# A change to a kernel

A Trainium2 kernel in raw Bass. Each change is traced through the code before it is run; then its result is given, and at the end why.

## The inputs

From the reference program:

~~~python
D_MODEL = 1024
BATCH = 1
SEQ = 512
DEPTH = 1
N_META = 16
D_MIX = D_MODEL
GLA_HEADS = 4
GLA_DK = D_MIX // 4 // GLA_HEADS
GLA_DV = D_MIX // 2 // GLA_HEADS
GLA_RANK = 16
GLA_TAU = 16.0
GLA_CHUNK = 64
GLA_PAD = GLA_CHUNK - N_META
SWA_HEADS = 8
SWA_KV_HEADS = 2
SWA_GROUP = SWA_HEADS // SWA_KV_HEADS
SWA_HD = D_MIX // 2 // SWA_HEADS
SWA_WINDOW = 128
SWA_BLOCK = 128
ROPE_DIM = SWA_HD // 4
ROPE_THETA = 500000.0
D_FF = 4 * D_MODEL
EPS = 1e-5
IN_SIZES = (GLA_HEADS * GLA_DK,
            GLA_HEADS * GLA_DK,
            GLA_HEADS * GLA_DV,
            GLA_HEADS * GLA_DV,
            GLA_RANK,
            SWA_HEADS * SWA_HD,
            SWA_KV_HEADS * SWA_HD,
            SWA_KV_HEADS * SWA_HD)
D_IN = sum(IN_SIZES)
CHUNK = 64
Q_BLOCK = 128
EPS_2 = 1e-6
DA_HEADS = 8
DA_HEAD_DIM = 64
DA_WIDTH = DA_HEADS * 2 * DA_HEAD_DIM
ROPE_THETA_2 = 10000.0
ML_HEADS = 4
ML_WIDTH = D_MODEL
ML_HEAD_DIM = ML_WIDTH // ML_HEADS
CONV_WIDTH = 4
D_FF_2 = 2816
def setup_inputs(seed=0):
    out = dict(first_inputs(seed))
    for name, value in second_inputs(seed + 1).items():
        if name != "x":
            out[name + "_2"] = value
    return out
def setup_inputs(seed=0):
    import zlib
    import numpy as np
    out = dict(_drawn_inputs(seed))
    spreads = {}
    factors = {'norm_mix_w': 2.874,
     'gla_norm_w': 5.855,
     'sinks': 64.0,
     'norm_ff_w': 3.049,
     'lambda_q1_2': 23.524,
     'lambda_k1_2': 64.0,
     'lambda_q2_2': 4.304,
     'lambda_k2_2': 2.802,
     'g_subln_2': 4.623,
     'conv_b_2': 8.0,
     'ml_skip_2': 8.0,
     'g_mlnorm_2': 7.05,
     'g_ff2_2': 3.032}
    for name, (base, spread) in spreads.items():
        noise = np.random.default_rng([zlib.crc32(name.encode()), seed]).standard_normal(out[name].shape)
        drawn = base * np.exp(spread * noise) if base else spread * noise
        out[name] = __import__('jax').numpy.asarray(drawn.astype(out[name].dtype))
    for name, factor in factors.items():
        out[name] = (out[name] * factor).astype(out[name].dtype)
    return out
~~~

## The kernel

This version passes the check below. Parts that the changes do not touch are left out, as marked.

~~~python
from contextlib import ExitStack
import numpy as np
import concourse.bass as bass
from concourse import mybir
F32 = mybir.dt.float32
F32R = mybir.dt.float32r
I32 = mybir.dt.int32
ALU = mybir.AluOpType
ACT = mybir.ActivationFunctionType
AX = mybir.AxisListType
P = 128
T = 512
META = 16
D = 1024
KT = D // P
# ... lines 16 to 24 left out
AH, AHD = 8, 64
# ... lines 26 to 38 left out
META_AFTER = {0: (0, 1), 2: (1, 2), 6: (5, 2), 13: (12, 2), 15: (14, 2)}
# ... lines 40 to 44 left out
SIDE = [("ga", 5 * D + P * j) for j in range(8)] + [("gb", 6 * D + P * j) for j in range(8)] + \
# ... lines 46 to 54 left out
C_FFA = C_FF1 + 4 * G_FF1
G_FF2 = DFF2 // (2 * P)
C_IN2 = C_FFA + 6 * G_FF2
C_SIDE = C_IN2 + len(IN2)
C_QKV = C_SIDE + len(SIDE)
# ... lines 60 to 62 left out
C_FFB = C_OUT2 + KT
# ... lines 64 to 103 left out
def build(nc, t, out):
    ctx = ExitStack()
    with ctx:
# ... lines 107 to 110 left out
        bank = [ctx.enter_context(nc.psum_tensor(f"bank{b}", [P, T], F32)) for b in range(8)]
# ... lines 112 to 129 left out
        ones = sb("ones", [P, P])
# ... lines 131 to 157 left out
        chunk_hi, chunk_lo, chunk_done = sem("chunk_hi"), sem("chunk_lo"), sem("chunk_done")
# ... lines 159 to 161 left out
        acc_done, H_added = sem("acc_done"), sem("H_added")
        S = {}
        def s(name):
            if name not in S:
                S[name] = sem(name)
            return S[name]
# ... lines 168 to 174 left out
        def cols(w, c0, n=P):
            return w[:, c0:c0 + n].rearrange("(k p) n -> p k n", p=P)
        def source(c):
            if c < C_OUT1:
                name, c0 = IN1[c]
# ... lines 180 to 207 left out
        H_base = {}
# ... lines 209 to 225 left out
        sq_own = [tl(k) for k in (18, 19, 24, 25, 26, 40, 41, 42)]
        own_sums, own_rstd = tl(31), tl(40)
# ... lines 228 to 294 left out
        A, B, E = tiles(0, 8), tiles(8, 8), tiles(32, 8)
        C = tl(16, 8).rearrange("p (b v) -> p b v", b=NB)
        Ct = tiles(16, 8)
# ... lines 298 to 303 left out
        amT = [tl(30).rearrange("p (b q) -> p b q", b=NB), tl(31).rearrange("p (b q) -> p b q", b=NB)]
# ... lines 305 to 308 left out
        after = sb("after", [P, P])
# ... lines 310 to 341 left out
        def _(sp):
# ... lines 343 to 354 left out
            def load_ffn(c0, i, static, steps):
                for j, src in enumerate(steps):
# ... lines 357 to 361 left out
                    sp.dma_start(dst, src).then_inc(landed[(static + j) % STAGES], 16)
# ... lines 363 to 402 left out
        def wait_landed(eng, c, static):
# ... lines 404 to 406 left out
            else:
                i, per, base = c
                eng.wait_ge(landed[st], i * (16 * per // STAGES) + ((base // STAGES + 1) * 16 + extra[st]))
        @block.scalar
        def _(act):
            link = Link(act, s("act_link"))
            A_ = nc.scalar.activation
            def hi(c, static=None):
                static = c if static is None else static
                if isinstance(c, int):
                    if c >= CHUNKS:
                        return
                    if c >= SPLITS:
                        act.wait_ge(chunk_done, c - SPLITS + 1)
                else:
                    i, per, base = c
                    act.wait_ge(chunk_done, i * per + (base - SPLITS + 1))
                wait_landed(act, c, static)
                A_(whi[:, static % SPLITS, :], stage[:, static % STAGES, :], ACT.Copy).then_inc(chunk_hi, 1)
            act.dma_start(ident[:, :], t["c_ident"]).then_inc(s("ident_loaded"), 16)
            def split_hi(n, kt, src, shift=0.0):
                if n > 0 and kt == 0:
                    act.wait_ge(chunk_done, split_last[n - 1] + 1)
                if isinstance(shift, float):
                    ins = A_(xhi[:, kt, :], src, ACT.Copy)
                else:
                    ins = A_(xhi[:, kt, :], src, ACT.Identity, bias=shift)
                ins.then_inc(s("x_rounded"), 1)
            def square(k, kt):
                act.wait_ge(H_added, norm_H[k] + kt + 1)
# ... lines 437 to 439 left out
            def norm(k, first=0):
# ... lines 441 to 443 left out
                for kt in range(first, KT):
# ... lines 445 to 447 left out
                    if k == 3:
                        A_(sq_own[kt], H[:, kt, :], ACT.Square).then_inc(s("own_ready"), 1)
# ... lines 450 to 478 left out
            def parameters():
# ... lines 480 to 483 left out
                A_(silu_c, par[:, pcol["c_2"]:pcol["c_2"] + KT], ACT.Silu).then_inc(s("act_once"), 1)
# ... lines 485 to 508 left out
            def fetch_rotated():
# ... lines 510 to 512 left out
                for hb in (0, 64):
                    for x, y in ((0, 8), (8, 0)):
                        act.dma_start(rot[hb + x:hb + x + 8, :, :], sqk[hb + y:hb + y + 8, :, :]).then_inc(s("rot_in"), 16)
                        act.dma_start(skmrot[hb + x:hb + x + 8, :], skm[hb + y:hb + y + 8, :]).then_inc(s("rot_in"), 16)
# ... lines 517 to 528 left out
            def meta_part(dst, c0):
                A_(dst, bank[3][:, c0:c0 + dst.shape[1]], ACT.Copy).then_inc(s("meta_out"), 1)
# ... lines 531 to 559 left out
            for c, (name, c0) in enumerate(IN1):
# ... lines 561 to 586 left out
                act.wait_ge(chunk_done, c + 1)
# ... lines 588 to 592 left out
                elif name == "lr":
                    ins = A_(lrT[:, META:], b[0:RANK, :], ACT.Copy)
                elif name == "gq":
                    ins = A_(gq[:, j, :], b, ACT.Copy, scale=GDK ** -0.5)
                elif name == "gv":
# ... lines 598 to 602 left out
                elif name == "sk":
                    ins = A_(sqk[:, 4, :], b, ACT.Copy)
                elif name == "sv":
                    ins = A_(tl(25), b, ACT.Copy)
                elif name == "sq":
                    ins = A_(sqk[:, j, :], b, ACT.Copy, scale=SHD ** -0.5)
                elif name == "gr":
                    ins = A_(gr[:, j, :], b, ACT.Silu)
# ... lines 611 to 647 left out
            for kt in range(4):
                split_hi(1, kt, mixo[kt])
            sw_mix(3)
            act.wait_ge(s("sw_mix"), NB)
            for kt in range(4, KT):
                split_hi(1, kt, mixo[kt])
# ... lines 654 to 657 left out
            def ffn1_group(g, chunk, last=False):
                hi(*chunk(0))
                for j in range(2):
                    act.wait_ge(chunk_done, 4 * g + (C_FF1 + j + 1))
# ... lines 662 to 667 left out
            HID0 = {"FF1": 0, "FFA": 2 * G_FF1, "FFB": 2 * G_FF1 + 2 * G_FF2}
            def ffn2_group(g, base, hid0, chunk, before_first=None, in_second=None, last=False):
                hi(*chunk(0))
                if before_first is not None:
                    before_first()
                for j in range(2):
                    act.wait_ge(chunk_done, 6 * g + (base + 2 * j + 1))
                    A_(act_t[j], bank[2 * j][:, :], ACT.Silu).then_inc(act_fn, 1)
                    if j == 1 and in_second is not None:
                        in_second()
                    hi(*chunk(1 + 2 * j))
                    act.wait_ge(hid_f32, 2 * g + (hid0 + j + 1))
# ... lines 680 to 684 left out
            ffn1_group(0, lambda j: (C_FF1 + j + AHEAD,))
            with act.Fori(0, (G_FF1 - 1) // 3 - 1) as i:
                for m in range(3):
                    b0 = C_FF1 + 4 + 4 * m + AHEAD
                    ffn1_group(i * 3 + (1 + m), lambda j: ((i, 12, b0 + j), b0 + j))
# ... lines 690 to 699 stand in the diff
                act.wait_ge(s("spread"), STD_NO[2] - 1)
                A_(own_rstd, bank[6][:, :], ACT.Copy).then_inc(s("own_out"), 1)
            ffn2_group(0, C_FFA, HID0["FFA"], lambda j: (C_FFA + j + AHEAD,), own_std, own_spread)
            with act.Fori(0, (G_FF2 - 1) // 2 - 1) as i:
                for m in range(2):
                    b0 = C_FFA + 6 + 6 * m + AHEAD
                    ffn2_group(i * 2 + (1 + m), C_FFA, HID0["FFA"], lambda j: ((i, 12, b0 + j), b0 + j))
            for g in range(G_FF2 - 2, G_FF2):
                ffn2_group(g, C_FFA, HID0["FFA"], lambda j: (C_FFA + 6 * g + j + AHEAD,), last=(g == G_FF2 - 1))
# ... lines 709 to 724 left out
            for n, (name, c0) in enumerate(IN2):
                c, j = C_IN2 + n, c0 // P % 8
# ... lines 727 to 731 left out
                act.wait_ge(chunk_done, c + 1)
# ... lines 733 to 735 left out
                elif name == "k":
# ... lines 737 to 745 left out
            def store_side(n, b):
                if n >= 2:
                    act.wait_ge(s(f"spilled{n % 2}"), 16 * (n // 2))
                if n in XM_AT:
# ... lines 750 to 752 left out
                    else:
                        act.wait_ge(s("conv"), k - 1)
# ... lines 755 to 765 left out
                A_(A[:, 4 * hh:4 * hh + 4, b * P:(b + 1) * P], bank[7][:, :].rearrange("p (h q) -> p h q", h=4), ACT.Copy,
                   scale=sc[:, 63:64]).then_inc(s("ya_out"), 1)
            def mixed_out(i):
                b = i // AH
                act.wait_ge(s("at_t"), i + 1)
# ... lines 771 to 776 stand in the diff
                    b, h = divmod(i, AH)
                    N = (b + 1) * P
                    act.wait_ge(s("at_nm"), i + 1)
                    for c in range(2):
                        p = 2 * (i % 2) + c
                        ins = A_(ex[i % 2][c][:, 0:N], ex[i % 2][c][:, 0:N], ACT.Exp, bias=anm[:, p:p + 1], accum_out=asum[:, p:p + 1])
                    ins.then_inc(s("at_exp"), 1)
                    hi(C_SIDE + i + AHEAD)
# ... lines 785 to 804 stand in the diff
                    for kt in range(KT):
                        split_hi(6, kt, Dt[:, kt, :])
# ... lines 807 to 813 stand in the diff
                            act.wait_ge(chunk_done, c + 1)
                        A_((Ct, B, Dt)[m][:, 4 * pair + q, :], bank[q][:, :], ACT.Copy).then_inc(s("qkv_out"), 1)
                    if c == C_QKV:
                        group_squares(7)
                    if c == C_QKV + 1:
                        group_out(7)
            act.wait_ge(s("ya_out"), 8)
            for kt in range(KT):
                split_hi(7, kt, A[:, kt, :])
# ... lines 823 to 829 left out
            for i in range(8):
# ... lines 831 to 833 left out
                if second:
                    A_(Dv[b].rearrange("p (i v) -> p i v", i=2)[:, :, MHD:MHD + 1], ones[:, 0:2].unsqueeze(2), ACT.Copy)
                A_(heads, bank[i % 4][:, :].rearrange("p (h v) -> p h v", h=2), ACT.Copy).then_inc(s("vt_out"), 1)
            def pa_evac(n):
                hi(C_PA + n + AHEAD)
                act.wait_ge(chunk_done, C_PA + n + 1)
# ... lines 840 to 858 left out
            for h in range(MH):
# ... lines 860 to 868 left out
                if h == MH - 1:
                    act.wait_ge(s("yb_ready"), MH - 1)
                    for kt in range(KT - 2):
                        split_hi(8, kt, E[:, kt, :])
                act.wait_ge(s(f"o_in{h % 2}"), 16 * (h // 2 + 1))
                A_(obuf[h % 2], obuf[h % 2], ACT.Sigmoid)
                for e in range(2):
                    ins = A_(E[:, 2 * h + e, :], E[:, 2 * h + e, :], ACT.Copy, scale=pc("ml_skip_2", 2 * h + e))
# ... lines 877 to 880 left out
            for kt in range(KT - 2, KT):
                split_hi(8, kt, E[:, kt, :])
            act.wait_ge(s("gates_in"), 32)
            for n in range(KT):
                A_(B[:, n, :], B[:, n, :], ACT.Sigmoid)
                A_(Ct[:, n, :], Ct[:, n, :], ACT.Sigmoid).then_inc(s("gates_ready"), 1)
                hi(C_PB + n + AHEAD)
            for kt in range(KT):
                act.wait_ge(s("merged"), kt + 1)
                split_hi(9, kt, A[:, kt, :])
# ... lines 891 to 895 left out
            ffn2_group(0, C_FFB, HID0["FFB"], lambda j: (C_FFB + j + AHEAD,))
            with act.Fori(0, (G_FF2 - 3) // 2) as i:
                for m in range(2):
                    b0 = C_FFB + 6 + 6 * m + AHEAD
                    ffn2_group(i * 2 + (1 + m), C_FFB, HID0["FFB"], lambda j: ((i, 12, b0 + j), b0 + j))
            for g in range(G_FF2 - 2, G_FF2):
                ffn2_group(g, C_FFB, HID0["FFB"], lambda j: (C_FFB + 6 * g + j + AHEAD,))
# ... lines 903 to 914 left out
        def _(pe):
            mm = nc.tensor.matmul
            def three(out, sh, sl, mh, ml, start, stop, **kw):
                mm(out, sh, mh, start=start, stop=False, **kw)
                mm(out, sh, ml, start=False, stop=False, **kw)
                return mm(out, sl, mh, start=False, stop=stop, **kw)
            def by_high(out, sh, sl, mh, start):
                mm(out, sh, mh, start=start, stop=False)
                mm(out, sl, mh, start=False, stop=False)
# ... lines 924 to 931 left out
            def project(c, out, static=None, filling=None, between=None):
                static = c if static is None else static
                wait_split(c)
                for kt in range(KT):
                    if filling is not None:
                        wait_high(filling, kt)
                        by_high(out, *w(static, kt), xhi[:, kt, :], kt == 0)
                        wait_low(filling, kt)
                        ins = mm(out, w(static, kt)[0], xlo[:, kt, :], start=False, stop=(kt == KT - 1))
                        continue
                    if between is not None:
                        between(kt)
                    ins = three(out, *w(static, kt), xhi[:, kt, :], xlo[:, kt, :], kt == 0, kt == KT - 1)
                return ins
            def project_two(c, outs, filling, lag, between=None):
                wait_split(c)
                for kt in range(KT + lag):
                    if kt < KT:
                        wait_high(filling, kt)
                        by_high(outs[0], *w(c, kt), xhi[:, kt, :], kt == 0)
                    if kt == lag:
                        wait_split(c + 1)
                    if lag == 0:
                        by_high(outs[1], *w(c + 1, kt), xhi[:, kt, :], kt == 0)
                    elif kt >= lag:
                        k2 = kt - lag
                        ins = three(outs[1], *w(c + 1, k2), xhi[:, k2, :], xlo[:, k2, :], k2 == 0, k2 == KT - 1)
                        if k2 == KT - 1:
                            ins.then_inc(chunk_done, 1)
                    if kt < KT:
                        wait_low(filling, kt)
                        for n in range(2 if lag == 0 else 1):
                            ins = mm(outs[n], w(c + n, kt)[0], xlo[:, kt, :], start=False, stop=(kt == KT - 1))
                            if kt == KT - 1:
                                ins.then_inc(chunk_done, 1)
                    if between is not None:
                        between(kt)
# ... lines 969 to 990 left out
            def idle_products(n, b=3):
                for _ in range(n):
                    mm(bank[b][:, 0:2 * P], ones[:, :], ones[:, :].unsqueeze(1).to_broadcast([P, 2, P]), start=True, stop=True)
# ... lines 994 to 1058 left out
            def meta_parts(c):
                c0, n = META_AFTER[c]
# ... lines 1061 to 1113 left out
            def state_parts():
                pe.wait_ge(s("act_once"), ONCE["kt_out"])
                for n in (1, 2, 0, 3):
# ... lines 1117 to 1120 left out
                    for j in range(2):
                        k, v = (kdmT[:, j * P:(j + 1) * P], vm) if n == 0 else (kdT[:, n - 1, j * P:(j + 1) * P], gv[:, n - 1, :])
                        ins = mm(bank[4 + n][:, j * 256:(j + 1) * 256], k, v[:, j * 256:(j + 1) * 256], start=True, stop=True)
                ins.then_inc(s("st_done"), 1)
            def linear_out():
                pe.wait_ge(s("st_ready"), 1)
                pe.wait_ge(s("meta_out"), 9)
                for c in range(NB):
                    for j in range(2):
                        mm(bank[4 + c][:, j * 256:(j + 1) * 256], T1[:, j, c * P:(c + 1) * P], state[:, c, j, :],
                           start=(j == 0), stop=False, skip_group_check=True)
                    for h in range(GH):
                        ins = mm(bank[4 + c][:, h * P:(h + 1) * P], AT[:, c, h, :], gv[:, c, h * P:(h + 1) * P],
# ... lines 1134 to 1136 left out
            def sw_score(b, n):
# ... lines 1138 to 1141 left out
                mm(out[:, k0:272], q, keys_w[r0:r0 + 64, at + k0:at + 272], start=True, stop=True).then_inc(s("sw_s"), 1)
# ... lines 1143 to 1171 left out
            for c, (name, c0) in enumerate(IN1):
# ... lines 1173 to 1178 left out
                elif sl + paired >= 3:
# ... lines 1180 to 1182 left out
                else:
                    pairs = {16: lambda kt: sw_pair(0, kt - 1) if kt % 2 else None,
                             18: lambda kt: first_turn(kt // 2) if kt % 2 else None}.get(c)
                    ins = project(c, out, between=pairs) if c else project_turning(c, out)
# ... lines 1187 to 1189 left out
                if c not in DONE_LATER:
                    ins.then_inc(chunk_done, 2 if paired or c - 1 in DONE_LATER else 1)
# ... lines 1192 to 1216 left out
            def sw_values(b):
# ... lines 1218 to 1224 left out
                for kb in ((0, 1, 2) if b else (1, 2)):
                    for g in range(SKV):
# ... lines 1227 to 1229 left out
                        ins = mm(value_bank(b)[64 * g:64 * g + 64, :], v, pt, start=(kb == (0 if b else 1)), stop=(kb == 2))
# ... lines 1231 to 1241 left out
                    sw_turn(b, n)
                sw_values(b)
            idle_products(4, 2)
            for c in range(C_OUT1, C_FF1):
                n = c - C_OUT1
# ... lines 1247 to 1257 stand in the diff
                    if j == 2 and before_third is not None:
                        before_third()
                    if j == 3 and before_fourth is not None:
                        before_fourth()
                    project(c0 + j, bank[j][:, :], static=st + j).then_inc(chunk_done, 1)
                def down(j, x):
                    ins = three(bank[(4 + x) % 8][:, :], *w(st + n1 + j, x), hidhi[:, j, :], hidlo[:, j, :], j == 0, j == 1)
                    if x == KT - 1:
                        ins.then_inc(chunk_done, 1)
                    elif j == 1:
                        ins.then_inc(acc_done, 1)
                if before_down is not None:
                    before_down()
                for j in range(2):
                    pe.wait_ge(hid_rounded, g * 2 + (hid0 + j + 1))
                    wait_split(c0 + n1 + j)
                    for x in range(4):
                        if j == 0 and not first:
                            pe.wait_ge(H_added, g * 8 + (hb - 8 + x + 1))
                        if x:
                            down(j, x)
                            continue
                        out, (sh, sl) = bank[4][:, :], w(st + n1 + j, 0)
                        by_high(out, sh, sl, hidhi[:, j, :], j == 0)
                        pe.wait_ge(hid_ready, g * 2 + (hid0 + j + 1))
                        ins = mm(out, sh, hidlo[:, j, :], start=False, stop=(j == 1))
                        if j == 1:
                            ins.then_inc(acc_done, 1)
                for x in range(4, KT):
                    for j in range(2):
                        down(j, x)
            HID0 = {"FF1": 0, "FFA": 2 * G_FF1, "FFB": 2 * G_FF1 + 2 * G_FF2}
            norm(1, [(s("sw_mix"), NB)])
            idle_products(2)
            spread(1)
            idle_products(3)
            ffn_group(0, C_FF1, 4, H_base["FF1"], 0, True, 2, C_FF1)
            with pe.Fori(0, (G_FF1 - 1) // 3) as i:
                for m in range(3):
                    ffn_group(i * 3 + (1 + m), C_FF1, 4, H_base["FF1"], 0, False, None, C_FF1 + 4 + 4 * m)
            def ada(q0, q1):
                pe.wait_ge(s("ada_acc"), q1 // 8)
                for q in range(q0, q1):
                    g, r = q % 4, q // 4
                    ins = mm(bank[4][32 * g:32 * g + 32, 0:P], comb[:, 31 - r:63 - r], acc_ada[:, q * P:(q + 1) * P],
                             start=(q < q0 + 4), stop=(q >= q1 - 4), skip_group_check=True)
                ins.then_inc(s("col_sums"), 1)
# ... lines 1305 to 1317 stand in the diff
                    ins = mm(bank[7][:, b:b + 1], own_sums[:, b * P:(b + 1) * P], sel1, start=True, stop=True)
                ins.then_inc(s("sq_used"), 1)
            def free_banks():
                pe.wait_ge(s("mods_out"), 1)
# ... lines 1322 to 1333 stand in the diff
                    ffn_group(i * 2 + (1 + m), C_FFA, 6, H_base["FFA"], HID0["FFA"], False, None, C_FFA + 6 + 6 * m)
            pe.wait_ge(H_added, H_base["OUT2"] - 4)
# ... lines 1336 to 1352 stand in the diff
                    project_pair(c, [bank[n % 4], bank[(n + 1) % 4]]).then_inc(chunk_done, 2)
                else:
                    project(c, out).then_inc(chunk_done, 1)
            UNITS = NB * AH
            def scores(i):
# ... lines 1358 to 1362 left out
                for c in range(2):
                    r = slice(64 * c, 64 * c + 64)
                    mm(bank[2 * c + i % 2][:, 0:(b + 1) * P], A[r, h, b * P:(b + 1) * P], B[r, h, 0:(b + 1) * P],
                       start=True, stop=True).then_inc(s("at_s"), 1)
            def turn(i):
                pe.wait_ge(s("am_ready"), i + 1)
                if i:
                    pe.wait_ge(s("amt_out"), i)
                for kb in range(i // AH + 1):
                    ins = nc.tensor.transpose(bank[4][:, kb * P:(kb + 1) * P], am[i % 2][:, kb * P:(kb + 1) * P], ident[:, :])
                ins.then_inc(s("at_t"), 1)
            def av(i):
                b, h = divmod(i, AH)
                pe.wait_ge(s("amt_out"), i + 1)
                if h % 4 == 0 and i:
                    pe.wait_ge(s("oa_out"), i // 4)
                for kb in range(b + 1):
                    ins = mm(bank[5][:, (h % 4) * P:(h % 4 + 1) * P], amT[i % 2][:, kb, :], C[:, kb, h * P:(h + 1) * P],
                             start=(kb == 0), stop=(kb == b))
                ins.then_inc(s("av_done"), 1)
                if h % 4 == 3:
                    pe.wait_ge(s("av_done"), i + 1)
# ... lines 1385 to 1396 left out
            for i in range(UNITS + 1):
                if i < UNITS:
                    if i:
                        pe.wait_ge(s("side_out"), i)
                    project(C_SIDE + i, bank[6][:, :], between=(lambda kt: turn(i - 1) if kt == KT // 2 else None) if i else None).then_inc(chunk_done, 1)
                    if i + 1 < UNITS:
# ... lines 1403 to 1408 left out
                if 1 <= i <= UNITS:
                    av(i - 1)
            def gate_logits(m):
                for i in range(8):
                    rows = 32 * (i % 4)
                    ins = mm(bank[7][rows:rows + 8, :], wif[:, 8 * m + i, :], (Ct, B, Dt)[m][:, i, :],
                             start=(m == 0 and i < 4), stop=(m == 2 and i >= 4), skip_group_check=True)
                return ins
            for k in range(6):
                m, pair = divmod(k, 2)
                c = C_QKV + k
# ... lines 1420 to 1427 stand in the diff
                        col = (2 * (q // 2) + kt) * MHD + e * P
                        ins = three(bank[q][:, :], whi[:, c % SPLITS, col:col + P], wlo[:, c % SPLITS, col:col + P],
                                    xhi[:, 2 * head + kt, :], xlo[:, 2 * head + kt, :], kt == 0, kt == 1)
                    ins.then_inc(chunk_done if q == 3 else s("qkv_done"), 1)
                if k == 1:
# ... lines 1433 to 1442 stand in the diff
            def value_turn(i):
                if i >= 4:
                    pe.wait_ge(s("vt_out"), i - 3)
                for q in range(4):
                    ins = nc.tensor.transpose(bank[i % 4][:, q * P:(q + 1) * P], Dt[:, 4 * (i % 2) + q, (i // 2) * P:(i // 2 + 1) * P], ident[:, :])
# ... lines 1448 to 1451 left out
            for at in range(2):
                ins = mm(bank[6][32 * at:32 * at + MH, :], msel[:, MH * at:MH * at + MH], g32, start=True, stop=True)
# ... lines 1454 to 1463 left out
            def pb_part(n, part):
                wait_split(C_PB + n)
                for kt in part:
                    if n == 0:
# ... lines 1468 to 1470 left out
                        ins = mm(bank[n][:, :], w(C_PB + n, kt)[0], xlo[:, kt, :], start=False, stop=(kt == KT - 1))
                        continue
                    ins = three(bank[n][:, :], *w(C_PB + n, kt), xhi[:, kt, :], xlo[:, kt, :], kt == 0, kt == KT - 1)
                if kt == KT - 1:
                    ins.then_inc(chunk_done, 1)
            def head_scores(h):
                for J in range(NB):
# ... lines 1478 to 1484 left out
                    mm(bank[i % 2][:, 0:N], rows4[:, h, :], R4[J], start=True, stop=False)
                    mm(bank[i % 2][:, 0:P], ident_r[:, :], after_r[:, :], start=False, stop=True).then_inc(s("wexp_in"), 1)
                    if i >= 2:
                        pe.wait_ge(s("pm_ready"), i - 1)
                    for e in range(2):
                        ins = mm(bank[2 + i % 2][:, 0:N], B[:, 2 * h + e, J * P:(J + 1) * P], Ct[:, 2 * h + e, J * P:T],
# ... lines 1491 to 1494 left out
            for h in range(MH):
# ... lines 1496 to 1499 left out
                for I in range(NB):
# ... lines 1501 to 1503 left out
                    for J in range(I + 1):
                        pt = PTm[h % 2][:, offs[J] + (I - J) * P:offs[J] + (I - J + 1) * P]
                        ins = mm(out[:, 0:MHD + 1], pt, Dv[J][:, v_at[h]:v_at[h] + MHD + 1], start=(J == 0), stop=(J == I))
# ... lines 1507 to 1526 left out
            for n in range(3, KT):
                if n >= 4:
                    pe.wait_ge(s("merged"), n - 3)
                project(C_PB + n, bank[n % 4][:, :]).then_inc(chunk_done, 1)
            for n in range(KT):
                pe.wait_ge(s("merged"), KT) if n == 0 else None
                if n >= 4:
                    pe.wait_ge(H_added, H_base["OUT2"] + n - 3)
                project(C_OUT2 + n, bank[n % 4][:, :], filling=9 if n == 0 else None).then_inc(chunk_done, 1)
            norm(5, [])
            idle_products(2)
            spread(5)
            idle_products(3)
            ffn_group(0, C_FFB, 6, H_base["FFB"], HID0["FFB"], True, 10, C_FFB)
            with pe.Fori(0, (G_FF2 - 1) // 2) as i:
                for m in range(2):
                    ffn_group(i * 2 + (1 + m), C_FFB, 6, H_base["FFB"], HID0["FFB"], False, None, C_FFB + 6 + 6 * m)
# ... lines 1544 to 1546 left out
            pe.wait_ge(H_added, norm_H[6] + 4)
# ... lines 1548 to 1553 left out
            pe.wait_ge(H_added, norm_H[6] + KT)
# ... lines 1555 to 1567 left out
        def _(dve):
            V = nc.vector
            link = Link(dve, s("dve_link"))
            def lo(c, static=None):
                static = c if static is None else static
# ... lines 1573 to 1576 left out
                else:
                    i, per, base = c
                    dve.wait_ge(chunk_hi, i * per + (base + 1))
                V.tensor_tensor(wlo[:, static % SPLITS, :], stage[:, static % STAGES, :],
                                whi[:, static % SPLITS, :].bitcast(F32), ALU.subtract).then_inc(chunk_lo, 1)
            def split_lo(n, kt, src, shift=None):
                dve.wait_ge(s("x_rounded"), 8 * n + kt + 1)
                if shift is None:
                    ins = V.tensor_tensor(xlo[:, kt, :], src, xhi[:, kt, :].bitcast(F32), ALU.subtract)
                else:
                    ins = V.scalar_tensor_tensor(out=xlo[:, kt, :], in0=src, scalar=shift, in1=xhi[:, kt, :].bitcast(F32),
                                                 op0=ALU.add, op1=ALU.subtract)
                ins.then_inc(x_ready, 1)
# ... lines 1590 to 1597 left out
            def norm(k, before_use=None, in_loop=None):
                rstd_diag(k)
                if before_use is not None:
                    before_use()
                dve.wait_ge(s("spread"), STD_NO[k] - 1)
                gain = {3: lambda kt: gain23[:, kt:kt + 1], 4: lambda kt: gscale[:, 8 + kt:9 + kt],
                        5: lambda kt: gscale[:, 16 + kt:17 + kt]}.get(k) or (lambda kt: pc(norm_g[k], kt))
# ... lines 1605 to 1611 stand in the diff
                            dve.wait_ge(x_ready, 8 * split_no[k] + kt - 3)
                        V.scalar_tensor_tensor(out=u0[kt % 4], in0=H[:, kt, :], scalar=gain(kt), in1=bank[6][:, :],
                                               op0=ALU.mult, op1=ALU.mult).then_inc(s("u_ready"), 1)
                    if kt:
                        dve.wait_ge(s("u_ready"), 8 * seq + kt)
                        split_lo(split_no[k], kt - 1, u0[(kt - 1) % 4],
                                 None if m is None else mods[:, 8 * m + kt - 1:8 * m + kt])
            V.memset(ones[:, :], 1.0)
# ... lines 1620 to 1694 left out
            def diff(lv):
# ... lines 1696 to 1698 left out
                first, second = halves(bx, n)
                d1, d2 = halves(DE[lv % 2], n)
                r = first[:, :, :, n - 1:n].to_broadcast([P, 2, T // (2 * n), n])
                V.tensor_tensor(d1, r, first, ALU.subtract)
# ... lines 1703 to 1711 left out
            def gate_sums():
# ... lines 1713 to 1718 left out
                for j in range(2):
                    for b in range(NB):
                        V.tensor_tensor_scan(gg[:, j, META + b * P:META + (b + 1) * P], ones[:, :], T1[:, j, b * P:(b + 1) * P],
                                             0.0, ALU.mult, ALU.add)
                    link(V.tensor_tensor_scan(gg[:, j, 0:META], ones[:, 0:META], e1m[:, j, :], 0.0, ALU.mult, ALU.add))
# ... lines 1724 to 1757 left out
            def states():
                dve.wait_ge(s("st_done"), 1)
                for n in range(NB):
                    for j in range(2):
                        for hh in range(2):
                            r, c0 = slice(64 * hh, 64 * hh + 64), 128 * hh
# ... lines 1764 to 1877 left out
            for c in range(C_OUT1, C_FF1):
# ... lines 1879 to 1884 left out
                dve.wait_ge(chunk_done, c + 1)
                V.tensor_tensor(H[:, n, :], H[:, n, :], bank[n % 4][:, :], ALU.add).then_inc(H_added, 1)
            def add_quad(g, base, per, quad, gate, then_norm=None):
                for x in range(4 * quad, 4 * quad + 4):
                    if then_norm is not None and 3 <= x < KT - 1:
                        sum_square(then_norm, x - 2)
                    if x < KT - 1:
                        dve.wait_ge(acc_done, g * 7 + (acc0[base] + x + 1))
                    else:
                        dve.wait_ge(chunk_done, g * per + (base + per))
                    V.scalar_tensor_tensor(out=H[:, x, :], in0=bank[(4 + x) % 8][:, :], scalar=gate(x), in1=H[:, x, :],
                                           op0=ALU.mult, op1=ALU.add).then_inc(H_added, 1)
# ... lines 1897 to 1900 left out
            HID0 = {C_FF1: 0, C_FFA: 2 * G_FF1, C_FFB: 2 * G_FF1 + 2 * G_FF2}
            def ffn_group(g, base, per, gate, chunk, then_norm=None, before_hidden=None, before_adds=None):
                hid0 = HID0[base]
                lo(*chunk(0))
                if before_hidden is not None:
                    before_hidden()
                for j in range(2):
                    dve.wait_ge(act_fn, g * 2 + (hid0 + j + 1))
                    if per == 4:
                        V.scalar_tensor_tensor(out=hid_t[j], in0=bank[j][:, :], scalar=0.0, in1=act_t[j],
                                               op0=ALU.max, op1=ALU.mult).then_inc(hid_f32, 1)
                    else:
                        dve.wait_ge(chunk_done, g * per + (base + 2 * j + 2))
                        V.tensor_tensor(hid_t[j], bank[2 * j + 1][:, :], act_t[j], ALU.mult).then_inc(hid_f32, 1)
                    if per == 4:
                        dve.wait_ge(hid_f32, g * 2 + (hid0 + j + 1))
                    else:
                        lo(*chunk(1 + 2 * j))
                    dve.wait_ge(hid_rounded, g * 2 + (hid0 + j + 1))
                    V.tensor_tensor(hidlo[:, j, :], hid_t[j], hidhi[:, j, :].bitcast(F32), ALU.subtract).then_inc(hid_ready, 1)
                    lo(*chunk(2 + 2 * j if per == 6 else 1 + j))
                if before_adds is not None:
                    before_adds()
                add_quad(g, base, per, 0, gate, then_norm)
                add_quad(g, base, per, 1, gate, then_norm)
                if then_norm is None:
                    lo(*chunk(per - 1))
# ... lines 1928 to 1930 left out
            ffn_group(0, C_FF1, 4, unit, lambda j: (C_FF1 + j + AHEAD,))
            with dve.Fori(0, (G_FF1 - 1) // 3 - 1) as i:
                for m in range(3):
                    b0 = C_FF1 + 4 + 4 * m + AHEAD
                    ffn_group(i * 3 + (1 + m), C_FF1, 4, unit, lambda j: ((i, 12, b0 + j), b0 + j))
            for g in range(G_FF1 - 3, G_FF1):
                ffn_group(g, C_FF1, 4, unit, lambda j: ffn_chunk(C_FF1 + 4 * g + j + AHEAD), 3 if g == G_FF1 - 1 else None)
# ... lines 1938 to 1949 left out
            def take_sums(n):
                dve.wait_ge(s("col_sums"), n)
# ... lines 1952 to 1956 left out
            def own_scale():
                dve.wait_ge(s("own_out"), 2)
# ... lines 1959 to 1965 left out
            lo(C_FFA - 1 + AHEAD)
            ffn_group(0, C_FFA, 6, lambda x: gate_half[:, x:x + 1], lambda j: (C_FFA + j + AHEAD,),
                      before_hidden=lambda: rstd_diag(2), before_adds=own_scale)
            with dve.Fori(0, (G_FF2 - 1) // 2 - 1) as i:
                for m in range(2):
                    b0 = C_FFA + 6 + 6 * m + AHEAD
                    ffn_group(i * 2 + (1 + m), C_FFA, 6, lambda x: gate_half[:, x:x + 1], lambda j: ((i, 12, b0 + j), b0 + j))
            for g in range(G_FF2 - 2, G_FF2):
                ffn_group(g, C_FFA, 6, lambda x: gate_half[:, x:x + 1], lambda j: ffn_chunk(C_FFA + 6 * g + j + AHEAD),
                          4 if g == G_FF2 - 1 else None)
            take_sums(3)
            norm(4, before_use=lambda: modulation(2, 24, 40, [(1, "g_mix_2")]), in_loop=lambda: take_sums(4))
# ... lines 1978 to 1995 left out
            UNITS = NB * AH
# ... lines 1997 to 2003 left out
            def conv(n, d):
                x = xm_t[n % 2]
                w = pc("conv_w_2", 8 * (CONV - 1 - d) + n)
                if d == 0:
                    dve.wait_ge(s("side_out"), XM_AT[n] + 1)
                    link(V.tensor_scalar(E[:, n, :], x, w, pc("conv_b_2", n), ALU.mult, ALU.add))
                else:
                    ins = V.scalar_tensor_tensor(out=E[:, n, d:], in0=x[:, 0:T - d], scalar=w, in1=E[:, n, d:],
# ... lines 2012 to 2014 left out
                    else:
                        ins.then_inc(s("conv"), 1)
            for i in range(UNITS + 1):
                if i < UNITS:
# ... lines 2019 to 2030 left out
                if i < UNITS:
# ... lines 2032 to 2036 left out
                    if i >= 2:
                        dve.wait_ge(s("at_t"), i - 1)
                    V.scalar_tensor_tensor(out=am[i % 2][:, 0:N], in0=e0, scalar=ar[:, p:p + 1], in1=e1,
                                           op0=ALU.mult, op1=ALU.add).then_inc(s("am_ready"), 1)
                g, ph = divmod(i - 5, 4)
                if ph == 0 and 0 <= g < 7:
                    group_normalise(g)
# ... lines 2044 to 2051 stand in the diff
                if k == 4:
                    for kt in range(KT):
                        split_lo(6, kt, Dt[:, kt, :])
                lo(C_QKV + k + AHEAD)
            for kt in range(KT):
                split_lo(7, kt, A[:, kt, :])
# ... lines 2058 to 2066 left out
            for b in range(NB):
                ins = V.tensor_tensor_scan(b4[:, b * P:(b + 1) * P], ones[0:MH, :], l4[:, b * P:(b + 1) * P], 0.0, ALU.mult, ALU.add)
# ... lines 2069 to 2112 left out
            for h in range(MH):
# ... lines 2114 to 2126 left out
                if h == MH - 1:
                    for kt in range(KT - 2):
                        split_lo(8, kt, E[:, kt, :])
# ... lines 2130 to 2141 left out
                for e in range(2):
                    y = E[:, 2 * h + e, :]
# ... lines 2144 to 2149 left out
                V.tensor_tensor(E[:, 2 * h:2 * h + 2, :], E[:, 2 * h:2 * h + 2, :], obuf[h % 2], ALU.mult).then_inc(s("yb_ready"), 1)
            dve.wait_ge(s("yb_ready"), MH)
            for kt in range(KT - 2, KT):
                split_lo(8, kt, E[:, kt, :])
            for n in range(KT):
# ... lines 2155 to 2159 left out
                dve.wait_ge(chunk_done, C_PB + n + 1)
                link(V.tensor_tensor(A[:, n, :], bank[n % 4][:, :], Ct[:, n, :], ALU.mult))
                V.tensor_tensor(A[:, n, :], A[:, n, :], Dt[:, n, :], ALU.add).then_inc(s("merged"), 1)
            for kt in range(KT):
                dve.wait_ge(s("merged"), kt + 1)
                split_lo(9, kt, A[:, kt, :])
            for n in range(KT):
# ... lines 2167 to 2171 left out
                dve.wait_ge(chunk_done, C_OUT2 + n + 1)
                V.scalar_tensor_tensor(out=H[:, n, :], in0=bank[n % 4][:, :], scalar=mods[:, 40 + n:41 + n], in1=H[:, n, :],
                                       op0=ALU.mult, op1=ALU.add).then_inc(H_added, 1)
            norm(5)
            ffn_group(0, C_FFB, 6, lambda x: gate_half[:, 8 + x:9 + x], lambda j: (C_FFB + j + AHEAD,))
            with dve.Fori(0, (G_FF2 - 3) // 2) as i:
                for m in range(2):
                    b0 = C_FFB + 6 + 6 * m + AHEAD
                    ffn_group(i * 2 + (1 + m), C_FFB, 6, lambda x: gate_half[:, 8 + x:9 + x], lambda j: ((i, 12, b0 + j), b0 + j))
            for g in range(G_FF2 - 2, G_FF2):
                ffn_group(g, C_FFB, 6, lambda x: gate_half[:, 8 + x:9 + x], lambda j: (C_FFB + 6 * g + j + AHEAD,),
# ... lines 2183 to 2190 left out
        def _(pool):
# ... lines 2192 to 2246 left out
            pool.wait_ge(s("av_done"), NB * AH)
# ... lines 2248 to 2292 left out
~~~

## The check

Each version is built for the chip and then run in the instruction-level simulator with its race detector on. The run must end, and the outputs must be finite and agree with the reference within bounds. A version can fail by a data race, a semaphore race, a deadlock, NaN or inf, wrong values, a read of memory that it has not written, or a refusal by the build. The simulator fills memory that was never written with NaN and refuses most reads of bytes that still belong to an earlier tile.

## Change 1, to the kernel above

~~~diff
--- before.py
+++ after.py
@@ -690,10 +690,10 @@
             for g in range(G_FF1 - 3, G_FF1):
                 ffn1_group(g, lambda j: (C_FF1 + 4 * g + j + AHEAD,), last=(g == G_FF1 - 1))
             norm(3)
-            act.wait_ge(s("col_sums"), 2)
-            A_(own_sums, bank[4][:, :], ACT.Copy).then_inc(s("own_out"), 1)
             hi(C_FFA - 1 + AHEAD)
             def own_std():
+                act.wait_ge(s("col_sums"), 2)
+                A_(own_sums, bank[3][:, :], ACT.Copy).then_inc(s("own_out"), 1)
                 act.wait_ge(s("sq_used"), STD_NO[2] - 1)
                 A_(std4, bank[7][:, 0:NB], ACT.Sqrt, scale=1.0 / D, bias=eps[:, 0:1]).then_inc(s("std_ready"), 1)
             def own_spread():
@@ -771,6 +771,14 @@
                 if i >= 2:
                     act.wait_ge(s("av_done"), i - 1)
                 A_(amT[i % 2][:, 0:b + 1, :], bank[4][:, 0:(b + 1) * P].rearrange("p (b q) -> p b q", q=P), ACT.Copy).then_inc(s("amt_out"), 1)
+            def silu_x(part):
+                for kt in part:
+                    act.wait_ge(s("conv"), kt + 1)
+                    A_(E[:, kt, :], E[:, kt, :], ACT.Silu).then_inc(s("xc_ready"), 1)
+            def split_x(part):
+                for kt in part:
+                    act.wait_ge(s("xc_ready"), kt + 1)
+                    split_hi(5, kt, E[:, kt, :])
             UNITS = NB * AH
             for i in range(UNITS + 1):
                 if i < UNITS:
@@ -785,20 +793,19 @@
                 g, ph = divmod(i - 5, 4)
                 if ph == 0 and 0 <= g < 7:
                     group_squares(g)
-                if i:
+                if 0 < i < UNITS:
                     mixed_out(i - 1)
                 if i == UNITS - 1:
-                    for kt in range(KT):
-                        act.wait_ge(s("conv"), kt + 1)
-                        A_(E[:, kt, :], E[:, kt, :], ACT.Silu).then_inc(s("xc_ready"), 1)
+                    silu_x(range(4))
+                    split_x(range(2))
                 if i < UNITS:
                     act.wait_ge(chunk_done, C_SIDE + i + 1)
                     store_side(i, bank[6][:, :])
                 if ph == 0 and 0 <= g < 7:
                     group_out(g)
-            for kt in range(KT):
-                act.wait_ge(s("xc_ready"), kt + 1)
-                split_hi(5, kt, E[:, kt, :])
+            split_x(range(2, 4))
+            silu_x(range(4, KT))
+            split_x(range(4, KT))
             for m in range(3):
                 if m == 2:
                     act.wait_ge(s("xm_in"), 16)
@@ -807,7 +814,7 @@
                 for pair in range(2):
                     c = C_QKV + 2 * m + pair
                     hi(c + AHEAD)
-                    for q in range(4):
+                    for q in range(4) if c > C_QKV else ():
                         if q < 3:
                             act.wait_ge(s("qkv_done"), 3 * (c - C_QKV) + q + 1)
                         else:
@@ -1247,11 +1254,11 @@
                 if n >= 4:
                     pe.wait_ge(H_added, n - 3)
                 project(c, bank[n % 4][:, :], filling=1 if n == 0 else None).then_inc(chunk_done, 1)
-            def ffn_group(g, base, per, hb, hid0, first, filling=None, static=None, before_down=None, before_third=None, before_fourth=None):
+            def ffn_group(g, base, per, hb, hid0, first, filling=None, static=None, before_down=None, before_third=None, before_fourth=None, between=None):
                 n1 = per - 2
                 c0, st = (g * per + base), static
                 if first:
-                    project_two(c0, [bank[0][:, :], bank[1][:, :]], filling, 2 if n1 == 2 else 0)
+                    project_two(c0, [bank[0][:, :], bank[1][:, :]], filling, 2 if n1 == 2 else 0, between)
                 for j in range(2 if first else 0, n1):
                     if not first:
                         pe.wait_ge(H_added, g * 8 + (hb - 8 + 4 + j + 1))
@@ -1305,13 +1312,14 @@
             def ada_turn(n):
                 pe.wait_ge(s("ada_out"), n)
                 nc.tensor.transpose(bank[5][:, 0:P], ada_sum, ident[:, :]).then_inc(s("ada_turned"), 1)
-            def own_parts():
-                for n in range(KT):
+            def own_parts(first):
+                for n in range(first, first + 4):
                     pe.wait_ge(s("own_ready"), n + 1)
                     g = n % 4
-                    ins = mm(bank[4][32 * g:32 * g + 32, :], ones[:, 0:32], sq_own[n], start=(n < 4), stop=(n >= 4),
+                    ins = mm(bank[3][32 * g:32 * g + 32, :], ones[:, 0:32], sq_own[n], start=(n < 4), stop=(n >= 4),
                              skip_group_check=True)
-                ins.then_inc(s("col_sums"), 1)
+                if first:
+                    ins.then_inc(s("col_sums"), 1)
             def own_total():
                 pe.wait_ge(s("own_out"), 1)
                 for b in range(NB):
@@ -1322,12 +1330,12 @@
                 pe.wait_ge(s("own_out"), 2)
             pe.wait_ge(H_added, H_base["FFA"] - 4)
             ada(0, 24)
+            own_parts(0)
             norm(3, [])
             ada_turn(1)
-            idle_products(1)
+            idle_products(3, 2)
             spread(3)
-            own_parts()
-            ffn_group(0, C_FFA, 6, H_base["FFA"], HID0["FFA"], True, 3, C_FFA,
+            ffn_group(0, C_FFA, 6, H_base["FFA"], HID0["FFA"], True, 3, C_FFA, between=lambda kt: own_parts(4) if kt == 2 else None,
                       before_down=free_banks, before_third=own_total, before_fourth=lambda: spread(2))
             with pe.Fori(0, (G_FF2 - 1) // 2) as i:
                 for m in range(2):
@@ -1336,17 +1344,18 @@
             ada(24, 40)
             norm(4, [])
             ada_turn(2)
-            idle_products(1)
+            idle_products(3)
             spread(4)
-            ada(40, 72)
             for n, (name, _) in enumerate(IN2):
                 c, out = C_IN2 + n, bank[n % 4][:, :]
                 if name in PAIRED and c % 2:
                     continue
                 if n == 0:
-                    project_two(c, [bank[0][:, :], bank[1][:, :]], 4, 0, lambda kt: ada_turn(3) if kt == 5 else None)
+                    project_two(c, [bank[0][:, :], bank[1][:, :]], 4, 0, lambda kt: ada(40, 72) if kt == 2 else None)
                 if n < 2:
                     continue
+                if n == 3:
+                    ada_turn(3)
                 if n >= 4:
                     pe.wait_ge(s("in2_out"), n - 3 + (name in PAIRED))
                 if name in PAIRED:
@@ -1420,8 +1429,10 @@
                 wait_split(c)
                 for q in range(4):
                     head, e = 2 * pair + q // 2, q % 2
-                    if k:
-                        pe.wait_ge(s("qkv_out"), 4 * k + q - 3)
+                    if k == 1:
+                        pe.wait_ge(s("q_out"), q + 1)
+                    elif k:
+                        pe.wait_ge(s("qkv_out"), 4 * (k - 1) + q - 3)
                     for kt in range(2):
                         if k % 4 == 0 or m == 0 or m == 2:
                             pe.wait_ge(x_ready, 8 * (5 if m < 2 else 6) + 2 * head + kt + 1)
@@ -1433,10 +1444,10 @@
                     group_turn(7)
                 if k == 3:
                     pe.wait_ge(s("ya_out"), 8)
-                    pe.wait_ge(s("qkv_out"), 16)
+                    pe.wait_ge(s("qkv_out"), 12)
                     gate_logits(0)
                     gate_logits(1)
-            pe.wait_ge(s("qkv_out"), 24)
+            pe.wait_ge(s("qkv_out"), 20)
             gate_logits(2).then_inc(s("gates_done"), 1)
             def pa_chunk(n):
                 project(C_PA + n, bank[pa_bank[n]][:, :], filling=7 if n == 0 else None).then_inc(chunk_done, 1)
@@ -1605,7 +1616,7 @@
                 seq = split_seq[k]
                 m = {3: 0, 4: 3, 5: 6}.get(k)
                 for kt in range(KT + 1):
-                    if kt == 4 and in_loop is not None:
+                    if kt == KT - 1 and in_loop is not None:
                         in_loop()
                     if kt < KT:
                         if kt >= 4:
@@ -2044,8 +2055,20 @@
                 for k, at in enumerate(XM_AT):
                     for d in ((0, 1), (2,), (3,))[i - at - 1] if at < i <= at + 3 else ():
                         conv(k, d)
-            for kt in range(KT):
+            dve.wait_ge(s("at_t"), UNITS)
+            dve.wait_ge(s("av_done"), UNITS - 2)
+            V.tensor_copy(amT[(UNITS - 1) % 2], bank[4][:, :].rearrange("p (b q) -> p b q", q=P)).then_inc(s("amt_out"), 1)
+            def take_query(q):
+                dve.wait_ge(*((s("qkv_done"), q + 1) if q < 3 else (chunk_done, C_QKV + 1)))
+                V.tensor_copy(Ct[:, q, :], bank[q][:, :]).then_inc(s("q_out"), 1)
+            for kt in range(4):
                 split_lo(5, kt, E[:, kt, :])
+            take_query(0)
+            take_query(1)
+            for kt in range(4, KT):
+                split_lo(5, kt, E[:, kt, :])
+                if kt in (5, 6):
+                    take_query(kt - 3)
             for k in range(6):
                 if k == 1:
                     group_normalise(7)
~~~

### Trace

**Step 1. Hunks in order.**
- ACT before FFA: the copy into `own_sums` moves into `own_std` and reads `bank[3]` instead of `bank[4]`.
- ACT units: `silu_x` and `split_x` cut the E loops in parts (`conv`, `xc_ready`, `x_rounded`). `mixed_out(31)` goes.
- ACT qkv: evacuation for `c == C_QKV` goes, with four `qkv_out`.
- PE `ffn_group`: a `between` argument reaches `project_two`.
- PE `own_parts(first)`: two halves, `bank[3]`, with `col_sums` only from the second.
- PE before FFA: `own_parts(0)` stands ahead of `norm(3, [])`, idle products go to bank 2, and `own_parts(4)` runs at kt 2.
- PE IN2: `ada(40, 72)` moves inside `project_two`, `ada_turn(3)` moves to n == 3, and there are three idle products in bank 3.
- PE qkv: `q_out` at k == 1, other `qkv_out` thresholds lowered by 4.
- DVE norm: `in_loop` at kt 7.
- DVE: last `amT` copy and four `take_query` copies into Ct.

**Step 2. Own-sum copy on ACT.** `own_std` is `before_first` of FFA group 0, so ACT copies after `hi(*chunk(0))`. It waits for `col_sums` 2: `ada(0, 24)` gives 1 and `own_parts(4)` gives 2. The PE reaches kt 2 of `project_two` once splits 0 to 2 exist. ACT's `norm(3)` comes before this wait, so its splits do not depend on it. The consumer `own_total` waits for `own_out` 1 and runs before the third projection, while bank 3 is projected into only at j == 3. The tail of bank 3's new use is ordered.

**Step 3. The head of bank 3's new use.** What held bank 3 before `own_parts(0)`? In the last FF1 group, `down` writes `bank[(4 + x) % 8]`: x = 0,1,2,3 gives banks 4,5,6,7, and x = 4,5,6,7 gives banks 0,1,2,3. Bank 3 therefore holds the accumulator of x = 7. The DVE evacuates it in `add_quad` quad 1 with `in0=bank[(4 + x) % 8][:, :]`, after waiting for `chunk_done` at x = 7, and then increments `H_added` for the eighth time in that group.

The PE's waits before its first write there are:
- `pe.wait_ge(H_added, H_base["FFA"] - 4)`. The base meaning follows from `g * 8 + (hb - 8 + x + 1)`: for g = 1, x = 0 it is hb + 1, so hb is the count before FFA group 0. Minus 4 means that adds x = 0..3 of the last FF1 group are done, and those free banks 4 to 7 only.
- `ada(0, 24)` waits for `ada_acc`, which concerns another accumulation, and writes bank 4, which that wait covers.
- `own_parts(0)` waits for `own_ready` 1 before its first matmul, and for 2, 3, 4 before the next three.

**Step 4. Does `own_ready` imply the add at x = 7?** ACT's `square(k, kt)` waits for `H_added, norm_H[k] + kt + 1`, and `A_(sq_own[kt], H[:, kt, :], ACT.Square)` stands in the loop over kt. For kt = 0 the input is H tile 0, for kt = 3 it is H tile 3. The printed requirement after the fourth is H tiles 0 to 3 added, which is the same count as the first wait. Lines 445 to 447 and the table `norm_H` are left out.

A bound also comes from the DVE: in the last FF1 group `then_norm` is 3, so for x = 3..6 it runs `sum_square(3, x - 2)`, that is tiles 1..4, before the add of x. The natural reading is that this sum uses ACT's squares tile by tile, so ACT has to process tiles up to 4 before the DVE gets to x = 6 and 7. That makes the own square of tile 3 earlier than the add of x = 7, not later. The body of `sum_square` is not printed, but no printed wait ties `own_ready` 4 to the eighth add.

**Step 5. The resulting interleaving.** With base count B = `H_base["FFA"]` - 8: at B + 4 the PE passes its first wait and runs `ada(0, 24)`. ACT finishes own square 0, then 1, 2, 3. The PE issues `mm(bank[3][0:32, :], ones[:, 0:32], sq_own[0], start=(n < 4) ...)`, then rows 32, 64, 96. Meanwhile the DVE is at x = 4..7, and its last add reads bank 3 on all 128 partitions. The write is a start matmul, so it replaces the FF1 down product. PE program order orders this write after the PE's own down matmuls, but not after a DVE read.

The Trainium skill, in "PSUM — Partial Sum Buffer", says that a TensorE write and a VectorE access to one bank and quadrant at once raise a collision and that software must guard by bank and quadrant. Here all four quadrants are hit.

**Step 6. Did the old code have the guard?** Old `own_parts()` used bank 4 after `norm(3, [])` and `spread(3)`. The idle product in bank 3 also followed `norm(3, [])`, which needs the sums over all tiles. The new `own_parts(0)` comes ahead of it. `own_parts(4)` is safe, since it follows `spread(3)`. Only the first half is exposed.

**Step 7. IN2 and `ada`.** `ada(40, 72)` at kt 2 gives `col_sums` 4. The DVE waits for it at kt 7, after splits 0 to 5, and the PE needs splits 0 to 2 only, so no cycle appears. `take_sums(3)` precedes the DVE's `norm(4)`, whose splits the PE waits for, so bank 4 has been read. `ada_turn(3)` waits for `ada_out` 3 after the first chunks, with the sums already requested.

**Step 8. Last unit.** The DVE copy waits for `at_t` 32 and `av_done` 30; `amT[1]` was last read by `av(29)`, whose increment is number 30. `turn(31)` waited for `amt_out` 31, so ACT's 31 increments precede the DVE's single one. VectorE may read PSUM and write SBUF. Whether the DVE waits for `av_done` 32 in iteration 32 of its loop stands in lines left out and is not guessed.

**Step 9. ACT split in unit 31.** `split_hi(5, 0)` waits for `chunk_done` of the last user of the old x, presumably side chunk 31. That projection needs `side_out` 31 and `turn(30)`, and `mixed_out(30)` comes before the split on ACT. Nothing after the split feeds it, so this does not block.

**Step 10. Queries.** At k = 0, heads 0 and 1 need `x_ready` up to split 3, and the DVE does four splits before `take_query(0)`. PE k = 1 waits for `q_out` 1..4. k = 2, q = 0 waits for `qkv_out` 1, the first evacuation of pair 1. k = 5, q = 3 waits for 16. Totals: 5 chunks of 4 give 20, and after k = 3 the count 12 covers k = 1 to 3. Ct overlays C, last read by `av(31)`, and PE matmuls complete in order before `qkv_done` 1. These counts agree.

**Step 11. Weighing.** The one fault found is the missing order between the DVE read of bank 3 at x = 7 and `own_parts(0)`. It comes early, ahead of every other changed wait in the second half. Lost FF1 output for tile 7 would also give wrong values on many schedules, but the race detector should speak first. The residual doubt is an unseen wait in ACT's `norm`. The forecast is a data race on bank 3.

Verdict before the run: it fails with a data race (chance of passing: 9 in 100).

### Result

The version failed with a data race.

~~~text
PsumBankConflict: PSUM bank conflict (core 0): PE WRITE(bank3) and the earlier DVE READ(bank3) both use PSUM bank 3, partitions 0-31, and nothing orders them: the earlier instruction is DVE instruction #595 and engine PE is only synchronized with DVE instructions through #588.
Prior Instruction I-10522 : DVE TensorScalarPtr wait:S[chunk_done]>=91 out=[dt.float32@H_set+3584:[[4096, 128], [1, 512]]] in=[dt.float32@bank3_set:[[512, 128], [1, 512]], dt.float32@sc_set+1:[[64, 128], [1, 1]], dt.float32@H_set+3584:[[4096, 128], [1, 512]]] op0=AluOpType.mult reverse0=False op1=AluOpType.add reverse1=False apply_transpose=False is_tensor_scalar_addr=False is_scalar_tensor_tensor=True is_tensor_tensor_scan=False negate_second_output=False  update:S[H_added]++1
Current Instruction I-5014 :  PE Matmult wait:S[own_ready]>=1 out=[dt.float32@bank3_set:[[512, 32], [1, 512]]] in=[dt.float32@arena_set+9216:[[22016, 128], [1, 512]], dt.float32@ones_set:[[128, 128], [1, 32]]] start_tensor_calc=True stop_tensor_calc=False tile_size=(128, 32) tile_position=(0, 0) 
~~~

## Trying a fix

Steps 3 to 5 found it. DVE instruction #595 reads H_set+3584, tile 7, from bank3; PE reaches only #588, and its Matmult's own_ready>=1 supplies no order. Before own_parts(0), all eight H_added increments are needed: H_base["FFA"], also covering idle writes to bank 2.

~~~diff
--- before.py
+++ after.py
@@ -1331,4 +1331,5 @@
             pe.wait_ge(H_added, H_base["FFA"] - 4)
             ada(0, 24)
+            pe.wait_ge(H_added, H_base["FFA"])
             own_parts(0)
             norm(3, [])
~~~

The wait orders the first bank 3 matmul after the DVE's eighth add. The PE has already issued every down product needed by that add, so no printed wait forms a cycle, and FFA adds come later. H_base["FFA"] is the count before FFA by the printed index arithmetic. The left-out bodies of norm and take_sums, and the changed last unit and query copies, may still hide another fault; the recounted totals favour a pass. Chance of passing: 83 in 100.

The patched version passed the check.

The run confirms that the eighth add was the missing order, and no later fault appeared; the patched version was not run on a chip. The wait cures the fault: while the sums stay in bank 3, no smaller count covers that bank's reader. Given up is the overlap of `own_parts(0)`, and of whatever in `norm(3, [])` could start early, with the last four adds. No other printed place needs mending.

## Why change 1 failed

The deciding rule is the check's: a TensorE write and an earlier VectorE read of the same PSUM bank and 32-partition quadrant need an order between them, whatever the columns or the data. Before the change the own sums went to bank 4, whose x = 0 add the count `H_base["FFA"] - 4` already covers. The result could be wrong on a chip as well: by the Trainium skill's PSUM page, such accesses at the same time raise a collision error and the read can return wrong data, and the start matmul overwrites the FF1 product if it comes before the read.

The trace in hindsight. The forecast was right, and steps 3 to 5 decided it. Step 4 leaned on the unprinted `sum_square` and `norm_H`; the detector's report that nothing orders the pair settles that doubt. Step 9 rested on "presumably" for the last user of x, and step 8 left the `av_done` wait unseen. The failing run stopped before both, but the patched version keeps those changes and passes. No second fault was named.

To carry over. When a matmul group is moved earlier or to another PSUM bank, find the last reader of that bank through the bank formula, and check that a wait before the first new write orders it after that read, as a count does that includes the reader's own increment.
